# A change to a kernel

A Trainium2 kernel in raw Bass. Each change is traced through the code before it is run; then its result is given, and at the end why.

## The inputs

From the reference program:

~~~python
D_MODEL = 1024
BATCH = 1
SEQ = 256
DEPTH = 2
HEAD_DIM = 64
GRID_W = 64
Q_BLOCK = 128
EPS = 1e-6
NEG_BIG = -1e30
F_MIN = 1e-6
A_HEADS = 6
A_KV_HEADS = 2
ROPE_THETA = 10000.0
B_HEADS = 4
B_KEY_DIM = 64
B_CHUNK = 64
C_HEADS = 6
C_KV_HEADS = 2
C_BRANCHES = ((128, 1), (512, 4), (2048, 16))
D_FF = 2816
CONV_W = 3
A_W = A_HEADS * HEAD_DIM
B_W = B_HEADS * HEAD_DIM
B_K = B_HEADS * B_KEY_DIM
C_W = C_HEADS * HEAD_DIM
MIX_W = A_W + B_W + C_W
SPLITS = (A_W, A_KV_HEADS * HEAD_DIM, A_KV_HEADS * HEAD_DIM,
          B_K, B_K, B_K, B_W, B_W,
          C_W, C_KV_HEADS * HEAD_DIM, C_KV_HEADS * HEAD_DIM)
IN_W = sum(SPLITS)
CONV_CH = 512
CONV_K = 3
FOX_HEADS = 8
FOX_WIDTH = FOX_HEADS * HEAD_DIM
EVEN_IN = 3 * CONV_CH + 3 * FOX_WIDTH + FOX_HEADS
NSA_GROUPS = 4
NSA_HPG = 4
NSA_HEADS = NSA_GROUPS * NSA_HPG
NSA_WIDTH = NSA_HEADS * HEAD_DIM
NSA_KV = NSA_GROUPS * HEAD_DIM
CMP_LEN = 32
CMP_STRIDE = 16
SLC_LEN = 64
SLC_TOPN = 16
WINDOW = 512
SLC_QCHUNK = 16
def setup_inputs(seed=0):
    out = dict(first_inputs(seed))
    for name, value in second_inputs(seed + 1).items():
        if name != "x":
            out[name + "_2"] = value
    return out
def setup_inputs(seed=0):
    import zlib
    import numpy as np
    out = dict(_drawn_inputs(seed))
    spreads = {}
    factors = {'norm_g': 4.089,
     'a_q_norm': 8.0,
     'a_k_norm': 8.0,
     'b_out_norm': 8.0,
     'c_q_norm': 8.0,
     'c_k_norm': 8.0,
     'conv_b': 5.767,
     'ada_b_2': 5.015,
     'norm_g_2': 2.739,
     'even_q_g_2': 56.248,
     'even_k_g_2': 56.525,
     'odd_b_gate_2': 64.0,
     'odd_q_g_2': 47.817,
     'odd_k_g_2': 43.206,
     'odd_cmp_pos_2': 50.295,
     'rel_table_2': 26.28,
     'even_b_f_2': 30.912,
     'odd_cmp_w1_2': 3.312,
     'odd_cmp_w2_2': 2.738,
     'peer_w_q_2': 3.102,
     'peer_keys_2': 3.149,
     'peer_u_2': 3.807,
     'peer_v_2': 3.122}
    for name, (base, spread) in spreads.items():
        noise = np.random.default_rng([zlib.crc32(name.encode()), seed]).standard_normal(out[name].shape)
        drawn = base * np.exp(spread * noise) if base else spread * noise
        out[name] = jnp.asarray(drawn.astype(out[name].dtype))
    for name, factor in factors.items():
        out[name] = (out[name] * factor).astype(out[name].dtype)
    return out
~~~

## The kernel

This version passes the check below. Parts that the changes do not touch are left out, as marked.

~~~python
import math
from contextlib import ExitStack
import numpy as np
import concourse.bass as bass
from concourse import mybir
F32 = mybir.dt.float32
U32 = mybir.dt.uint32
ALU = mybir.AluOpType
ACT = mybir.ActivationFunctionType
AX = mybir.AxisListType
P = 128
D = 1024
T = 256
HD = 64
DC = D // P
TT = T // P
DEPTH = 2
# ... lines 18 to 20 left out
FF = 2816
FC = FF // P
GRID_W = 64
# ... lines 24 to 30 stand in the diff
PH, NK, TOPK = 8, 128, 16
U_IN, U_OUT, U_UP, U_DOWN = 22, DC, 2 * FC, FC
U_LAYER = U_IN + U_OUT + U_UP + U_DOWN
U_FOX = 25 + DC
U_NSA = 21 + 8 + DC
U_PQ = DC
B_FOX = DEPTH * U_LAYER
B_PEER = (B_FOX + U_FOX + U_PQ, B_FOX + U_FOX + U_PQ + 2 * NK + U_NSA + U_PQ)
B_NSA = B_PEER[0] + 2 * NK
NG = NK // RING
def columns():
    at, n = {}, 0
# ... lines 43 to 53 left out
        at[name] = n
# ... lines 55 to 63 left out
N_CONST = _n
# ... lines 65 to 131 left out
def lay_out(x):
    A = np.asarray
# ... lines 134 to 136 left out
    xT = g["x"][0].T.reshape(DC, P, T).transpose(1, 0, 2)
# ... lines 138 to 182 left out
    for l in range(DEPTH):
# ... lines 184 to 193 left out
        rows = g["w_out"][l].reshape(16, HD, D)
# ... lines 195 to 227 left out
    rows = g["odd_w_out_2"][0].reshape(16, HD, D)
# ... lines 229 to 245 left out
def build(nc, io, out):
    ctx = ExitStack()
    with ctx:
        sb = lambda name, shape, dt=F32: ctx.enter_context(nc.sbuf_tensor(name, shape, dt))
        sems = {}
        def sem(name):
            if name not in sems:
                sems[name] = ctx.enter_context(nc.semaphore(name))
            return sems[name]
        ring = sb("ring", [P, RING, DC, P])
        xT = sb("xT", [P, DC, T])
        hT = sb("hT", [P, DC, T])
        consts = sb("consts", [P, N_CONST])
        params = sb("params", [P, N_COL])
        mod = sb("mod", [P, 2 * DEPTH, 6, DC])
        gscale = sb("gscale", [P, 2 * DEPTH, 2, DC])
        std = sb("std", [P, T])
        rstd = sb("rstd", [P, T])
        epsc = sb("epsc", [P, 1])
        sums = sb("sums", [P, 4, 2])
# ... lines 266 to 271 stand in the diff
            n = int(np.prod(shape))
            v = arena[:, top[0]:top[0] + n]
            top[0] += n
            assert top[0] <= 128 * T, top[0]
            if len(shape) == 1:
                return v
            names = "abcde"[:len(shape)]
            return v.rearrange(f"p ({' '.join(names)}) -> p {' '.join(names)}", **dict(zip(names[1:], shape[1:])))
        const = lambda name: consts[:, CONST[name][0]:CONST[name][1]]
        ident, ones, blk, rot = const("ident"), const("ones"), const("blk"), const("rot")
        cos, sin, iota, half, lvl = const("cos"), const("sin"), const("iota"), const("half"), const("lvl")
        sel8 = const("sel8").rearrange("p (h m) -> p h m", h=8)
        cmask = const("cmask").rearrange("p (t n) -> p t n", t=TT)
        def col(name, l=None, k=0, n=1):
# ... lines 286 to 292 stand in the diff
        lmask = mixc[:, N_ALIBI:N_ALIBI + N_LM].rearrange("p (l t) -> p l t", l=7)
        causal = mixc[:, N_ALIBI + N_LM:]
        common = top[0]
        mixT = place(DC, T)
        sq = place(DC, T)
        levels = top[0]
        dl = place(2, 4, T)
        eq, ek = place(2, 4, T), place(2, 4, T)
        after_levels, top[0] = top[0], levels
# ... lines 302 to 307 left out
        top[0] = after_levels
        mixers = top[0]
# ... lines 310 to 321 left out
        first_end = top[0]
        top[0] = mixers
# ... lines 324 to 329 stand in the diff
        rsF = place(8, T)
        kzF = place(4, 2, T)
        vF = place(4, TT, 2, P)
        cum, lsig, fzero = place(T), place(T), place(T)
        top[0] = mixers
# ... lines 335 to 340 left out
        top[0] = 0
# ... lines 342 to 351 left out
        gates = place(TT, 48)
# ... lines 353 to 356 left out
        acts_g = arena[:, :].rearrange("p (g k t) -> p g k t", k=RING, t=T)
        top[0] = NK // 2 * T
# ... lines 359 to 370 left out
        chosen = place(TT, 3, PH, TOPK)
        gsum = place(TT, PH)
        chT = sb("chT", [P, 3, T])
        keysb = sb("keysb", [P, 2 * NK])
# ... lines 375 to 381 stand in the diff
        PTb = lambda u: lev[1][:, 512 * (u % 2):512 * (u % 2) + 512].rearrange("p (h c q) -> p h c q", h=2, c=2)
        job = {}
        NATT = 12
# ... lines 385 to 387 left out
        for l in range(DEPTH):
            plan(("norm", 2 * l), 1)
            plan(("in", l), U_IN // 2)
# ... lines 391 to 431 left out
        def units_of(l):
            us = []
            for q, kz, v, al, o in ((rawA, kzA, vA, None, 0), (rawC, kzC, vC, alibi, 5)):
                for p in range(3):
                    for t in range(TT):
                        b = None if al is None else al[:, p::3, window(t)]
                        us.append(Unit(q[:, p, t * P:(t + 1) * P], kz, v, b, mixT[:, o + p, t * P:(t + 1) * P]))
            return us
# ... lines 440 to 444 left out
        def nsa_units():
            us = []
            for c in range(8):
                g2, j = c // 4, c % 4
                for t in range(TT):
                    for br in range(2):
                        at = (8 * g2 + j) * 3 + 1 + br
                        us.append(Unit(rawQ[:, c, t * P:(t + 1) * P], kzN[:, br, g2], vN[:, br, g2],
                                       bias[:, 2 * c:2 * c + 2, :] if t else bias[:, 2 * c:2 * c + 2, P:T],
                                       mixT[:, c, t * P:(t + 1) * P], gate=gates[:, t, at:at + 13:12],
                                       pre=(Vc[:, g2, j], pcT[:, t, g2]) if br == 0 else None,
                                       first=br == 0, last=br == 1))
            return us
# ... lines 458 to 463 stand in the diff
            def seq(ins, signal=chain, value=None):
                if value is None:
                    n[signal] = n.get(signal, 0) + 1
                    ins.then_inc(sem(signal), 1)
                    eng.wait_ge(sem(signal), n[signal])
                else:
                    ins.then_inc(signal, 1)
                    eng.wait_ge(signal, value)
# ... lines 472 to 489 stand in the diff
                    sp.wait_ge(sem("units_used"), u - RING + 1)
# ... lines 491 to 507 stand in the diff
                    groups = src[p].rearrange("(g k) p n -> g k p n", k=RING)
                    with sp.Fori(0, NG) as g:
                        for k in range(RING):
                            sp.wait_ge(sem("units_used"), g * RING + (base + k - RING + 1))
                            sp.dma_start(ring[:, (base + k) % RING].rearrange("p (o c) n -> p o (c n)", o=1),
                                         groups[bass.ds(g, 1), k].rearrange("o p n -> p o n"))\
                                .then_inc(sem(f"unit_in{(base + k) % RING}"), 16)
            sp.dma_start(keysb[:, :], io["small"][:, 2 * P:4 * P]).then_inc(sem("keys_in"), 16)
            sp.dma_start(w2bd[:, :, :].rearrange("p a m -> p (a m)"), io["small"][:, 0:2 * P]).then_inc(sem("w2_in"), 16)
            for k in range(U_FOX + U_PQ):
                load_unit(io["stream_fox"][k], B_FOX + k)
            load_experts(0)
            for k in range(U_NSA + U_PQ):
                load_unit(io["stream_nsa"][k], B_NSA + k)
                if k == 0:
                    sp.wait_ge(sem("sums_y"), 1)
                    sp.dma_start(relc, io["rel"]).then_inc(sem("rel_in"), 16)
                    sp.dma_start(keysb[:, :], io["small"][:, 4 * P:6 * P]).then_inc(sem("keys_in"), 16)
            load_experts(1)
            sp.wait_ge(sem("x_ready"), 8)
            sp.dma_start(out, xT[:, :, :]).then_inc(sem("out_written"), 16)
            sp.wait_ge(sem("out_written"), 16)
        @ex.tensor
        def _(pe):
            state = {"unit": -1, "pending": False}
            def mm(o, lhsT, rhs, start=True, stop=True, signal=None, **kw):
                ins = nc.tensor.matmul(o, lhsT, rhs, start=start, stop=stop, **kw)
                if signal is not None:
                    ins.then_inc(signal, 1)
                elif state["pending"]:
                    ins.then_inc(sem("units_used"), 1)
                    state["pending"] = False
            def next_unit():
# ... lines 541 to 544 left out
                pe.wait_ge(sem(f"unit_in{u % RING}"), 16 * (u // RING + 1))
# ... lines 546 to 574 left out
            def level(l, k):
# ... lines 576 to 578 left out
                if l > 0 and k < 2:
                    pe.wait_ge(sem("pt_ready"), l * NATT)
# ... lines 581 to 591 left out
            def attention(name, us, u0):
# ... lines 593 to 632 left out
            pe.wait_ge(sem("consts_in"), 16)
            for l in range(DEPTH):
# ... lines 635 to 670 left out
                pe.wait_ge(*freed("att", l, NATT - 1))
                pe.wait_ge(*freed("att", l, NATT - 2))
# ... lines 673 to 682 left out
                for k in range(4):
                    b = open_job("down", l, k)
                    for j in range(2):
                        for c in range(FC):
                            at = (2 * k + j) * FC + c
                            if at % 8 == 0:
                                w = next_unit()
                            if k == 0 and j == 0:
                                pe.wait_ge(sem("z_ready"), l * FC + c + 1)
                            mm(b[:, j * T:(j + 1) * T], w[:, at % 8], zT[:, c], c == 0, c == FC - 1,
                               filled("down", l, k)[0] if j and c == FC - 1 else None)
            def scores_of_keys(p):
                pe.wait_ge(sem("keys_in"), 16 * (p + 1))
                for k in range(4):
                    b = open_job("pq", p, k)
                    tile_T(b, 0, hT, None, first=k == 0, h0=8 * (5 + 2 * p))
                    tile_T(b, 1, hT, filled("pq", p, k)[0])
# ... lines 700 to 706 left out
                        mm(b[:, j * T:(j + 1) * T], qP[:, h, (k // 4) * P:(k // 4 + 1) * P], keysb[:, :],
                           signal=filled("ps", p, k)[0] if j else None)
            def experts(p):
# ... lines 710 to 719 stand in the diff
                            for c in range(DC):
                                ins = nc.tensor.matmul(banks[k // 2][:, (k % 2) * T:(k % 2 + 1) * T],
                                                       ring[:, u % RING, c], hT[:, c], start=c == 0, stop=c == DC - 1)
                                if c == 0:
# ... lines 724 to 762 stand in the diff
                state["pending"] = False
            def mm_(o, lhsT, rhs, signal=None):
                ins = nc.tensor.matmul(o, lhsT, rhs, start=True, stop=True)
                if signal is not None:
                    ins.then_inc(signal, 1)
# ... lines 768 to 882 left out
        def _(act):
            seq = counter(act, "act_chain")
            A = nc.scalar.activation
            def wait(*sv):
                act.wait_ge(*sv)
            def norm(o):
                if o:
                    wait(sem("x_ready"), o)
                A(sq, xT[:, :, :], ACT.Square).then_inc(sem("sq_ready"), 1)
# ... lines 892 to 895 left out
                for c in range(DC):
                    wait(sem("h_scaled"), 8 * o + c + 1)
                    A(hT[:, c], hT[:, c], ACT.Identity, bias=mod[:, l, 3 * w, c:c + 1]).then_inc(sem("h_ready"), 1)
            def drain(dst, *j):
                wait(*filled(*j))
                A(dst, bank_of(*j)[:, :], ACT.Copy).then_inc(freed(*j)[0], 1)
            def roots(dst, name, l, n):
                for i in range(n):
                    wait(*filled(name, l, i))
                    A(dst[:, 2 * i:2 * i + 2], bank_of(name, l, i)[:, :].rearrange("p (a t) -> p a t", a=2), ACT.Sqrt,
                      bias=epsc[:, :], scale=1.0 / HD).then_inc(freed(name, l, i)[0], 1)
# ... lines 907 to 919 left out
            def attention(name, us, u0):
                n, jobs = len(us), 0
                ends = []
                mids = 0
                for un in us:
                    if un.last:
                        ends.append(filled(*name, jobs))
                        jobs += 1
                    else:
                        mids += 1
                        ends.append((sem("pv_mid"), mids))
                for step in range(n + 2):
                    if step < n:
                        u, nk = u0 + step, keys_of(us[step])
                        wait(sem("max_ready"), u + 1)
                        if u >= 3:
                            wait(sem("pt_filled"), u - 2)
                        for hh in range(2):
                            A(pr[:, u % 3, hh, 0:nk], sc[:, u % 2, hh, 0:nk], ACT.Exp, bias=nmax[:, u % 4, hh:hh + 1],
                              accum_out=sums[:, u % 4, hh:hh + 1]).then_inc(sem("exp_ready"), 1)
                    if 0 <= step - 2 < n:
                        u = u0 + step - 2
                        nc_ = keys_of(us[step - 2]) // P
                        wait(sem("pt_filled"), u + 1)
                        if step - 2 >= 2:
                            wait(*ends[step - 4])
                        A(pt[:, u % 2, :, 0:nc_], PTb(u)[:, :, 0:nc_], ACT.Copy).then_inc(sem("pt_ready"), 1)
            def experts(p):
# ... lines 948 to 955 left out
                if p == 0:
                    act.sem_inc(sem("act_freed"), 4)
                def gelu(g0, g1):
                    with act.Fori(g0, g1) as g:
                        for k in range(4):
# ... lines 961 to 970 stand in the diff
                        .then_inc(sem("chosen_T"), 1)
# ... lines 972 to 985 stand in the diff
                wait(sem("f_ready"), l + 1)
                A(C2, fk, ACT.Ln).then_inc(sem("logf"), 1)
                drain(qB[:, 0:2], "in", l, 2)
                drain(qB[:, 2:4], "in", l, 3)
                for k in range(4, 11):
                    if k < 6:
                        drain(rawA[:, 2 * (k - 4):2 * (k - 4) + 2], "in", l, k)
                    elif k < 8:
                        drain(rawC[:, 2 * (k - 6):2 * (k - 6) + 2], "in", l, k)
                    elif k == 8:
                        wait(*filled("in", l, k))
                        b = bank_of("in", l, k)
                        for i, v in enumerate((vA, vC)):
                            for hh in range(2):
                                src = b[:, i * T:(i + 1) * T].rearrange("p (t c) -> p t c", t=TT)[:, :, hh * HD:(hh + 1) * HD]
                                ins = A(v[:, :, hh, hh * HD:(hh + 1) * HD], src, ACT.Copy)
                                last = i == 1 and hh == 1
                                ins.then_inc(freed("in", l, k)[0] if last else sem("act_free"), 1)
                    elif k == 9:
                        wait(*filled("in", l, k))
                        b = bank_of("in", l, k)
                        for i in range(2):
                            for hh in range(2):
                                src = b[:, i * T:(i + 1) * T].rearrange("p (t c) -> p t c", t=TT)[:, :, hh * HD:(hh + 1) * HD]
                                ins = A(vB[:, :, 2 * i + hh, hh * HD:(hh + 1) * HD], src, ACT.Copy)
                                last = i == 1 and hh == 1
                                ins.then_inc(freed("in", l, k)[0] if last else sem("vz_ready") if i == 1 and hh == 0 else sem("act_free"), 1)
# ... lines 1013 to 1033 left out
                act.sem_inc(freed("ob", l, 0)[0], 1)
                wait(*filled("statB", l, 0))
                A(rsq[:, 0:2], bank_of("statB", l, 0)[:, :].rearrange("p (a t) -> p a t", a=2), ACT.Sqrt,
                  bias=epsc[:, :], scale=1.0 / HD).then_inc(freed("statB", l, 0)[0], 1)
                A(gB, gB, ACT.Silu).then_inc(sem("gate_silu"), 1)
                norm(2 * l + 1)
                for k in range(FC):
# ... lines 1041 to 1044 left out
                    for hh in range(2):
                        n = hh * FC + k
                        A(cv[:, g % 4, hh], bank_of("up", l, k)[:, hh * T:(hh + 1) * T], ACT.Identity,
                          bias=col("cb", l, n), scale=col("cw1", l, n)).then_inc(sem("conv_mid"), 1)
                    if k:
# ... lines 1050 to 1053 left out
                        A(sa[:, gp % 2], cv[:, gp % 4, 0], ACT.Silu).then_inc(sem("a_silu"), 1)
                gp = l * FC + FC - 1
                wait(*freed("up", l, FC - 1))
                wait(sem("z_ready"), gp - 1)
                A(sa[:, gp % 2], cv[:, gp % 4, 0], ACT.Silu).then_inc(sem("a_silu"), 1)
# ... lines 1059 to 1083 left out
            A(lsig, lsig, ACT.Exp, scale=-1.0).then_inc(sem("f_e"), 1)
# ... lines 1085 to 1116 left out
            A(gates, gates, ACT.Exp).then_inc(sem("g_exp"), 1)
            for kv in range(2):
# ... lines 1119 to 1123 left out
                if kv == 0:
                    act.sem_inc(sem("hid_ready"), 1)
# ... lines 1126 to 1132 left out
            act.sem_inc(sem("kcsq_ready"), 1)
# ... lines 1134 to 1150 left out
            A(kcrs, bank_of("statK", 0)[:, 0:2 * N_CMP].rearrange("p (c n) -> p c n", c=2), ACT.Sqrt, bias=epsc[:, :],
              scale=1.0 / HD).then_inc(freed("statK", 0)[0], 1)
# ... lines 1153 to 1161 left out
        def _(pool):
            G = nc.gpsimd
            seq = counter(pool, "pool_chain")
            def attention(name, us, u0):
                for k in range(len(us)):
                    u = u0 + k
                    pool.wait_ge(sem("rinv_ready"), u + 1)
                    if u >= 3:
                        pool.wait_ge(sem("pt_filled"), u - 2)
                    for hh in range(2):
                        ins = G.tensor_scalar(dg[:, u % 3, hh], ident, rinv[:, u % 4, hh:hh + 1], None, ALU.mult)
                        ins.then_inc(sem("diag_ready") if hh else sem("diag_half"), 1)
            pool.wait_ge(sem("consts_in"), 16)
            for l in range(DEPTH):
                for k in range(8):
                    pool.wait_ge(sem("decays"), (l * 8 + k + 1) * 4)
                    pool.wait_ge(sem("keys_ready"), l + 1)
                    G.tensor_tensor(ek[:, k % 2], ek[:, k % 2], fk, ALU.mult).then_inc(sem("keys_decayed"), 1)
                attention(("att", l), units_of(l), l * NATT)
                for k in range(FC):
                    g = l * FC + k
                    pool.wait_ge(sem("a_silu"), g + 1)
                    G.tensor_tensor(zT[:, k], sa[:, g % 2], cv[:, g % 4, 1], ALU.mult).then_inc(sem("z_ready"), 1)
# ... lines 1185 to 1202 stand in the diff
        @ex.vector
        def _(dve):
            V = nc.vector
            seq = counter(dve, "dve_chain")
            def wait(*sv):
                dve.wait_ge(*sv)
            ada_n = [0]
# ... lines 1210 to 1218 stand in the diff
            def mods(l, a, b):
                m = mod[:, l, a:b]
                seq(V.tensor_tensor(m, m, col("bada", l, a * DC, (b - a) * DC).rearrange("p (a c) -> p a c", c=DC), ALU.add))
                for w in range(2):
                    if a <= 3 * w + 1 < b:
                        g = col(f"ng{w + 1}", l, 0, DC) if l < DEPTH else col("png", None, ((l - DEPTH) * 2 + w) * DC, DC)
                        seq(V.tensor_scalar(gscale[:, l, w], mod[:, l, 3 * w + 1], 1.0, None, ALU.add))
                        seq(V.tensor_tensor(gscale[:, l, w], gscale[:, l, w], g, ALU.mult))
            def norm(o):
                l, w = o // 2, o % 2
                wait(*freed("norm", o, 0))
                seq(V.reciprocal(rstd[:, :], std[:, :]))
# ... lines 1231 to 1238 stand in the diff
                        n = 2 * k + j
                        ins = V.scalar_tensor_tensor(out=xT[:, n], in0=b[:, j * T:(j + 1) * T],
                                                     scalar=mod[:, l, which, n:n + 1], in1=xT[:, n],
                                                     op0=ALU.mult, op1=ALU.add)
                        if j == 1:
                            ins.then_inc(freed(*name, k)[0], 1)
                        else:
# ... lines 1246 to 1257 stand in the diff
                        if b is None:
                            seq(V.tensor_scalar(sc[:, u % 2], S(u), SCALE, None, ALU.mult), "scores_read")
                        else:
                            seq(V.scalar_tensor_tensor(out=sc[:, u % 2, :, 0:nk], in0=S(u)[:, :, 0:nk], scalar=SCALE, in1=b,
                                                       op0=ALU.mult, op1=ALU.add), "scores_read")
                        seq(V.tensor_reduce(nmax[:, u % 4], sc[:, u % 2, :, 0:nk], AX.X, ALU.max))
                        seq(V.tensor_scalar(nmax[:, u % 4], nmax[:, u % 4], -1.0, None, ALU.mult), "max_ready")
                    if 0 <= step - 1 < n:
                        u = u0 + step - 1
                        wait(sem("exp_ready"), 2 * (u + 1))
                        if u >= 4:
                            wait(sem("diag_ready"), u - 3)
                        gate = us[step - 1].gate
                        if gate is None:
                            seq(V.reciprocal(rinv[:, u % 4], sums[:, u % 4]), "rinv_ready")
                        else:
                            seq(V.reciprocal(rinv[:, u % 4], sums[:, u % 4]))
                            seq(V.tensor_tensor(rinv[:, u % 4], rinv[:, u % 4], gate, ALU.mult), "rinv_ready")
                    if 0 <= step - 4 < n and us[step - 4].last:
                        j = (*name, jobs)
                        jobs += 1
                        wait(*filled(*j))
                        seq(V.tensor_copy(us[step - 4].out, bank_of(*j)[:, 0:P]), *freed(*j))
# ... lines 1281 to 1294 left out
            seq(V.tensor_scalar(lbt[:, 6:8], lbt[:, 4:6], -1.0, 1.0, ALU.mult, ALU.add))
            wait(sem("c_silu"), 1)
            do_ada(16)
# ... lines 1298 to 1306 stand in the diff
                    wait(sem("consts_in"), 16)
                for k in range(2):
                    wait(*filled("in", l, k))
# ... lines 1310 to 1312 left out
                    dve.sem_inc(sem("fx_ready"), 1)
# ... lines 1314 to 1326 left out
                wait(sem("mixc_in"), 16)
# ... lines 1328 to 1366 left out
                seq(V.tensor_scalar(kzA[:, 0], rawA[:, 3], half[:, 0:1], None, ALU.mult))
                seq(V.tensor_scalar(kzA[:, 1], rawA[:, 3], half[:, 1:2], None, ALU.mult), "qkA")
# ... lines 1369 to 1371 left out
                                           op0=ALU.mult, op1=ALU.mult))
                seq(V.scalar_tensor_tensor(out=kzC[:, 0], in0=rawC[:, 3], scalar=col("ck_lo", l), in1=rsq[:, 3],
# ... lines 1374 to 1385 stand in the diff
                    g = l * FC + k
                    wait(sem("conv_mid"), 2 * (g + 1))
                    b = bank_of("up", l, k)
                    for hh in range(2):
                        n = hh * FC + k
# ... lines 1391 to 1395 left out
                                                     in1=c[:, 0:T - 1], op0=ALU.mult, op1=ALU.add)
                        if hh:
# ... lines 1398 to 1408 stand in the diff
                for hh, g in enumerate((lo, hi)):
                    last = V.scalar_tensor_tensor(out=dst[:, :, hh], in0=raw, scalar=g, in1=rs, op0=ALU.mult, op1=ALU.mult)
# ... lines 1411 to 1413 left out
            def choose(p):
                for t in range(TT):
# ... lines 1416 to 1435 left out
                    g = chosen[:, t, 2]
# ... lines 1437 to 1440 left out
                    for s in range(2):
                        at = caf[:, t, s].rearrange("p h r -> p (h r)").unsqueeze(2).broadcast_to([P, PH * TOPK, TOPK])
                        io16 = iota[:, 0:TOPK].unsqueeze(1).broadcast_to([P, PH * TOPK, TOPK])
                        seq(V.tensor_tensor(hit, io16, at, ALU.is_equal))
# ... lines 1445 to 1450 stand in the diff
                    seq(V.tensor_tensor(g, g, gsum[:, t].unsqueeze(2).broadcast_to([P, PH, TOPK]), ALU.mult), "chosen")
# ... lines 1452 to 1485 stand in the diff
                                               scalar=mod[:, 2 + p, 5, c:c + 1], in1=xT[:, c], op0=ALU.mult, op1=ALU.add))
                dve.sem_inc(sem("x_ready"), 1)
# ... lines 1488 to 1521 left out
            dve.sem_inc(sem("vF_ready"), 1)
# ... lines 1523 to 1539 left out
            dve.sem_inc(sem("vN_ready"), 1)
# ... lines 1541 to 1546 left out
            dve.sem_inc(sem("Vc_ready"), 1)
# ... lines 1548 to 1558 left out
            dve.sem_inc(sem("kzc_ready"), 1)
# ... lines 1560 to 1582 left out
INPUTS = ("xT_in", "params", "consts", "mixer_consts", "rel", "c_rows", "ada", "small",
          "stream_first", "stream_fox", "stream_nsa", "peer_u", "peer_v")
def kernel(**inputs):
# ... lines 1586 to 1589 left out
    io = {n: nc.dram_tensor("in_" + n, arrays[n].shape, F32, kind="ExternalInput").ap() for n in INPUTS}
# ... lines 1591 to 1594 left out
~~~

## The check

Each version is built for the chip and then run in the instruction-level simulator with its race detector on. The run must end, and the outputs must be finite and agree with the reference within bounds. A version can fail by a data race, a semaphore race, a deadlock, NaN or inf, wrong values, a read of memory that it has not written, or a refusal by the build. The simulator fills memory that was never written with NaN and refuses most reads of bytes that still belong to an earlier tile.

## Change 1, to the kernel above

~~~diff
--- before.py
+++ after.py
@@ -24,7 +24,7 @@
 SCALE = HD ** -0.5
 UNIT = 1024
 RING = 8
-ADA_RING = 2
+ADA_RING = 4
 ADA = 6 * DC
 N_CMP, CMP_LEN, CMP_STRIDE = 15, 32, 16
 NSA_H, REL_BUCKETS, REL_MAX = 16, 32, 128
@@ -266,6 +266,7 @@
         nmax = sb("nmax", [P, 4, 2])
         rinv = sb("rinv", [P, 4, 2])
         lbt = sb("lbt", [P, 8, 4])
+        extra = sb("extra", [P, 2 * UNIT])
         arena = sb("arena", [P, 128 * T])
         top = [0]
         def place(*shape):
@@ -286,7 +287,7 @@
             at = COL[name if l is None else (name, l)] + k
             return params[:, at:at + n]
         crow = place(2, D)
-        ada = place(ADA_RING, D)
+        ada = place(2, D)
         junk = place(D)
         mixc = place(N_ALIBI + N_LM + N_CAUSAL)
         alibi = mixc[:, 0:N_ALIBI].rearrange("p (h x) -> p h x", h=6)
@@ -324,6 +325,11 @@
         zT = place(FC, T)
         cv = place(4, 2, T)
         sa = place(2, T)
+        top[0] = levels
+        ada_first = [place(D) for _ in range(6)]
+        top[0] = mixers
+        ada_first += [place(D) for _ in range(10)]
+        ada_slot = lambda n: ada_first[n] if n < 16 else (ada[:, n % 4] if n % 4 < 2 else extra[:, (n % 2) * D:(n % 2 + 1) * D])
         top[0] = mixers
         cbT, prod, cmid = place(4, T), place(4, T), place(4, T)
         rawF = place(8, T)
@@ -375,7 +381,9 @@
         w2bd = sb("w2bd", [P, 2, P])
         turn = sb("turn", [P, 2, 4])
         zero = sb("zero", [P, P])
-        hot = hT[:, :, :].rearrange("p (b o g) t -> p b o (g t)", b=2, o=2)
+        hot_r = extra[:, 0:8 * P].rearrange("p (b x) -> p b x", b=2)
+        hot_c = extra[:, 8 * P:12 * P].rearrange("p (b x) -> p b x", b=2)
+        HALF = NK // 2
         banks = [ctx.enter_context(nc.psum_tensor(f"bank{i}", [P, 512], F32)) for i in range(4)]
         lev = [ctx.enter_context(nc.psum_tensor(f"lev{i}", [P, 1024], F32)) for i in range(2)]
         S = lambda u: lev[0][:, 512 * (u % 2):512 * (u % 2) + 512].rearrange("p (h k) -> p h k", h=2)
@@ -458,6 +466,7 @@
         keys_of = lambda un: un.bias.shape[-1] if un.bias is not None else T
         A0, F0, N0 = 0, DEPTH * NATT, DEPTH * NATT + 8
         N_ATT = N0 + 32
+        ADA_TURNS = [[24] + [2] * FC + [7] * 4, [24] + [2] * FC + [7] * 4]
         ex = ctx.enter_context(nc.Block())
         def counter(eng, chain):
             n = {}
@@ -472,18 +481,18 @@
             return seq
         @ex.sync
         def _(sp):
-            sp.dma_start(consts[:, :], io["consts"]).then_inc(sem("consts_in"), 16)
+            sp.dma_start(crow[:, 0], io["c_rows"][:, 0]).then_inc(sem("c_in"), 16)
             sp.dma_start(params[:, :], io["params"]).then_inc(sem("params_in"), 16)
-            sp.dma_start(crow, io["c_rows"]).then_inc(sem("c_in"), 16)
-            sp.dma_start(xT[:, :, :], io["xT_in"]).then_inc(sem("x_in"), 16)
             ada_n = [0]
             def load_ada(k):
                 for _ in range(min(k, 4 * ADA - ada_n[0])):
                     n = ada_n[0]
-                    if n >= ADA_RING:
+                    if n >= 16 + ADA_RING:
                         sp.wait_ge(sem("ada_used"), n - ADA_RING + 1)
-                    sp.dma_start(ada[:, n % ADA_RING, :], io["ada"][n // ADA, n % ADA])\
-                        .then_inc(sem(f"ada_in{n % ADA_RING}"), 16)
+                    elif n >= 16:
+                        sp.wait_ge(sem("ada_used"), 16)
+                    arrived = sem(f"ada_first{n // 2}") if n < 16 else sem(f"ada_in{n % ADA_RING}")
+                    sp.dma_start(ada_slot(n), io["ada"][n // ADA, n % ADA]).then_inc(arrived, 16)
                     ada_n[0] += 1
             def load_unit(src, u):
                 if u >= RING:
@@ -491,17 +500,25 @@
                 sp.dma_start(ring[:, u % RING].rearrange("p c n -> p (c n)"), src)\
                     .then_inc(sem(f"unit_in{u % RING}"), 16)
             load_ada(16)
-            sp.dma_start(mixc, io["mixer_consts"]).then_inc(sem("mixc_in"), 16)
+            sp.dma_start(xT[:, :, :], io["xT_in"]).then_inc(sem("x_in"), 16)
+            sp.dma_start(consts[:, :], io["consts"]).then_inc(sem("consts_in"), 16)
             for l in range(DEPTH):
+                turns = iter(ADA_TURNS[l][1:])
                 for k in range(U_LAYER):
-                    u = l * U_LAYER + k
-                    load_unit(io["stream_first"][u], u)
-                    if l == 0 and k < 8:
-                        load_ada(4)
-                    if k >= U_IN + U_OUT and k < U_IN + U_OUT + U_UP and k % 2:
-                        load_ada(3 if l == 0 else 4)
-                    if k == U_LAYER - 1 and l == 1:
-                        load_ada(4 * ADA - ada_n[0])
+                    load_unit(io["stream_first"][l * U_LAYER + k], l * U_LAYER + k)
+                    if l == 0 and k == 3:
+                        sp.dma_start(mixc, io["mixer_consts"]).then_inc(sem("mixc_in"), 16)
+                    if l == 0 and k == 4:
+                        sp.dma_start(crow[:, 1], io["c_rows"][:, 1]).then_inc(sem("c_in"), 16)
+                    if k == U_IN + U_OUT - 1:
+                        load_ada(ADA_TURNS[l][0])
+                    at = k - (U_IN + U_OUT)
+                    if at >= 6 and at % 2 == 0 and at < U_UP + 6:
+                        load_ada(next(turns))
+                    elif at >= U_UP + 6:
+                        load_ada(next(turns, 0))
+                for n in turns:
+                    load_ada(n)
             def load_experts(p):
                 for side, src in enumerate((io["peer_u"], io["peer_v"])):
                     base = B_PEER[p] + side * NK
@@ -710,10 +727,22 @@
                 base = B_PEER[p]
                 for k in range(4):
                     pe.wait_ge(*freed("ps", p, 4 + k))
-                def inputs(g0, g1):
+                def gates_of(half, g, k, bank):
+                    q = (2 * p + half) * (T // 4) + k
+                    g8 = (g - (NG // 2 if half == 0 else 0)) * RING
+                    pe.wait_ge(sem("hot_rows"), g8 + (q + 1))
+                    pe.wait_ge(sem("hot_cols"), g8 + (q + 1))
+                    pe.wait_ge(sem("gates_used"), g8 + (q + 1))
+                    for t in range(4):
+                        ins = nc.tensor.matmul(bank[:, t * HALF:(t + 1) * HALF], hot_r[:, k % 2, t * P:(t + 1) * P],
+                                               hot_c[:, k % 2, t * HALF:(t + 1) * HALF], start=True, stop=True)
+                    ins.then_inc(sem("gates_filled"), 1)
+                def inputs(g0, g1, gates):
                     with pe.Fori(g0, g1) as g:
                         for k in range(RING):
                             u = base + k
+                            if gates:
+                                gates_of(0, g, k, lev[k % 2])
                             pe.wait_ge(sem(f"unit_in{u % RING}"), g * 16 + 16 * (u // RING + 1))
                             if k % 2 == 0:
                                 pe.wait_ge(sem("act_freed"), g * 4 + (p * 4 * NG + k // 2 + 1))
@@ -724,39 +753,36 @@
                                     ins.then_inc(sem("units_used"), 1)
                                 if c == DC - 1 and k % 2:
                                     ins.then_inc(sem("act_filled"), 1)
-                inputs(0, NG // 2)
+                inputs(0, NG // 2, False)
                 for t in range(TT):
                     pe.wait_ge(sem("chosen"), p * TT + t + 1)
                     for o in range(3):
                         mm_(lev[t][:, o * P:(o + 1) * P], chosen[:, t, o].rearrange("p h r -> p (h r)"), ident,
                             sem("chosen_filled") if o == 2 else None)
-                inputs(NG // 2, NG)
+                pe.wait_ge(sem("chosen_T"), (p + 1) * TT)
+                inputs(NG // 2, NG, True)
+                pe.wait_ge(sem("gates_used"), (2 * p + 1) * (T // 4) + 2)
                 pe.wait_ge(sem("act_freed"), (p + 1) * 4 * NG + 4)
-                with pe.Fori(0, T // 8) as g:
-                    for k in range(2):
-                        pe.wait_ge(sem("hot_rows"), g * 2 + (p * T // 4 + k + 1))
-                        pe.wait_ge(sem("hot_cols"), g * 2 + (p * T // 4 + k + 1))
-                        pe.wait_ge(sem("gates_used"), g * 2 + (p * T // 4 + k + 1))
-                        for t in range(4):
-                            ins = nc.tensor.matmul(banks[k][:, t * P:(t + 1) * P], hot[:, k, 0, t * P:(t + 1) * P],
-                                                   hot[:, k, 1, t * P:(t + 1) * P], start=True, stop=True)
-                        ins.then_inc(sem("gates_filled"), 1)
-                pe.wait_ge(sem("chosen_T"), (p + 1) * TT)
                 for b in range(4):
                     nc.tensor.matmul(lev[b // 2][:, (b % 2) * 512:(b % 2 + 1) * 512], zero[:, :], consts[:, 0:512],
                                      start=True, stop=True)
-                pe.wait_ge(sem("gates_used"), (p + 1) * T // 4 + 2)
-                base = B_PEER[p] + NK
-                with pe.Fori(0, NG) as g:
-                    for k in range(RING):
-                        u = base + k
-                        pe.wait_ge(sem(f"unit_in{u % RING}"), g * 16 + 16 * (u // RING + 1))
-                        for c in range(DC):
-                            ins = nc.tensor.matmul(lev[c // 4][:, (c % 4) * T:(c % 4 + 1) * T], ring[:, u % RING, c],
-                                                   acts_g[:, bass.ds(g, 1), k], start=False, stop=True,
-                                                   skip_group_check=True)
-                            if c == 0:
-                                ins.then_inc(sem("units_used"), 1)
+                base2 = B_PEER[p] + NK
+                def outputs(g0, g1, gates):
+                    with pe.Fori(g0, g1) as g:
+                        for k in range(RING):
+                            u = base2 + k
+                            if gates:
+                                gates_of(1, g, k, banks[k % 2])
+                            pe.wait_ge(sem(f"unit_in{u % RING}"), g * 16 + 16 * (u // RING + 1))
+                            for c in range(DC):
+                                ins = nc.tensor.matmul(lev[c // 4][:, (c % 4) * T:(c % 4 + 1) * T], ring[:, u % RING, c],
+                                                       acts_g[:, bass.ds(g, 1), k], start=False, stop=True,
+                                                       skip_group_check=True)
+                                if c == 0:
+                                    ins.then_inc(sem("units_used"), 1)
+                outputs(0, NG // 2, True)
+                pe.wait_ge(sem("gates_used"), (2 * p + 2) * (T // 4) + 2)
+                outputs(NG // 2, NG, False)
                 nc.tensor.matmul(lev[1][:, 512:1024], zero[:, :], consts[:, 0:512], start=False, stop=True,
                                  skip_group_check=True).then_inc(sem("sums_y"), 1)
                 state["unit"] += 2 * NK
@@ -961,10 +987,11 @@
                             act.wait_ge(sem("act_filled"), g * 4 + (p * 4 * NG + k + 1))
                             A(acts_g[:, bass.ds(g, 1), 2 * k:2 * k + 2], banks[k][:, :]
                               .rearrange("p (o a t) -> p o a t", o=1, a=2), ACT.Gelu_apprx_tanh).then_inc(sem("act_freed"), 1)
+                gelu(0, NG // 2 - 2)
                 for t in range(TT):
                     wait(sem("gate_diff"), p * TT + t + 1)
                     A(chosen[:, t, 2], chosen[:, t, 2], ACT.Exp).then_inc(sem("gate_exp"), 1)
-                gelu(0, NG // 2)
+                gelu(NG // 2 - 2, NG // 2)
                 for t in range(TT):
                     wait(sem("chosen_filled"), p * TT + t + 1)
                     A(chT[:, :, t * P:(t + 1) * P], lev[t][:, 0:3 * P].rearrange("p (o q) -> p o q", o=3), ACT.Copy)\
@@ -972,14 +999,16 @@
                 gelu(NG // 2, NG)
             wait(sem("eps_set"), 1)
             wait(sem("c_in"), 16)
-            seq(A(crow, crow, ACT.Silu), "c_silu")
+            seq(A(crow[:, 0], crow[:, 0], ACT.Silu), "c_silu")
             wait(sem("params_in"), 16)
             wait(sem("lb_max"), 1)
             A(lbt[:, 2:4], lbt[:, 2:4], ACT.Exp).then_inc(sem("lb_exp"), 1)
             wait(sem("x_in"), 16)
             for l in range(DEPTH):
                 norm(2 * l)
-                wait(sem("consts_in"), 16)
+                if l == 0:
+                    wait(sem("c_in"), 32)
+                    A(crow[:, 1], crow[:, 1], ACT.Silu).then_inc(sem("c_silu"), 1)
                 for k in range(2):
                     wait(sem("fx_ready"), 2 * l + k + 1)
                     A(fk[:, 2 * k:2 * k + 2], fk[:, 2 * k:2 * k + 2], ACT.Exp).then_inc(sem("f_exp"), 1)
@@ -1185,18 +1214,20 @@
             attention(("attF",), fox_units(), F0)
             def hot_columns(p):
                 pool.wait_ge(sem("chosen_T"), (p + 1) * TT)
-                pool.wait_ge(sem("act_filled"), (p + 1) * 4 * NG)
                 cols = chT[:, 1].rearrange("p (g k t) -> p g k t", k=2, t=4)
-                with pool.Fori(0, T // 8) as g:
-                    for k in range(2):
-                        pool.wait_ge(sem("gates_used"), g * 2 + (p * T // 4 + k + 1))
-                        pool.sem_inc(sem("pool_step"), 1)
-                        G.tensor_copy(turn[:, k:k + 1], cols[:, bass.ds(g, 1), k]).then_inc(sem("turn"), 1)
-                        pool.wait_ge(sem("turn"), g * 2 + (p * T // 4 + k + 1))
-                        pool.sem_inc(sem("pool_step"), 1)
-                        for t in range(4):
-                            ins = G.tensor_scalar(hot[:, k, 1, t * P:(t + 1) * P], iota, turn[:, k, t:t + 1], None, ALU.is_equal)
-                        ins.then_inc(sem("hot_cols"), 1)
+                for half in range(2):
+                    q = (2 * p + half) * (T // 4)
+                    with pool.Fori(0, T // 8) as g:
+                        for k in range(2):
+                            pool.wait_ge(sem("gates_used"), g * 2 + (q + k + 1))
+                            pool.sem_inc(sem("pool_step"), 1)
+                            G.tensor_copy(turn[:, k:k + 1], cols[:, bass.ds(g, 1), k]).then_inc(sem("turn"), 1)
+                            pool.wait_ge(sem("turn"), g * 2 + (q + k + 1))
+                            pool.sem_inc(sem("pool_step"), 1)
+                            for t in range(4):
+                                ins = G.tensor_scalar(hot_c[:, k, t * HALF:(t + 1) * HALF], iota[:, half * HALF:(half + 1) * HALF],
+                                                      turn[:, k, t:t + 1], None, ALU.is_equal)
+                            ins.then_inc(sem("hot_cols"), 1)
             hot_columns(0)
             attention(("attN",), nsa_units(), N0)
             hot_columns(1)
@@ -1210,9 +1241,14 @@
             def do_ada(k):
                 for _ in range(min(k, 4 * ADA - ada_n[0])):
                     n = ada_n[0]
-                    wait(sem(f"ada_in{n % ADA_RING}"), 16 * (n // ADA_RING + 1))
+                    if n < 16:
+                        wait(sem(f"ada_first{n // 2}"), 32)
+                    else:
+                        wait(sem(f"ada_in{n % ADA_RING}"), 16 * ((n - 16) // ADA_RING + 1))
+                    if n == DEPTH * ADA:
+                        wait(sem("c_silu"), 2)
                     l, ch = n // ADA, n % ADA
-                    seq(V.tensor_tensor_reduce(out=junk, in0=ada[:, n % ADA_RING], in1=crow[:, l // DEPTH], scale=1.0,
+                    seq(V.tensor_tensor_reduce(out=junk, in0=ada_slot(n), in1=crow[:, l // DEPTH], scale=1.0,
                                                scalar=0.0, op0=ALU.mult, op1=ALU.add,
                                                accum_out=mod[:, l, ch // DC, ch % DC:ch % DC + 1]), "ada_used")
                     ada_n[0] += 1
@@ -1231,8 +1267,9 @@
                 for c in range(DC):
                     V.scalar_tensor_tensor(out=hT[:, c], in0=xT[:, c], scalar=gscale[:, l, w, c:c + 1], in1=rstd[:, :],
                                            op0=ALU.mult, op1=ALU.mult).then_inc(sem("h_scaled"), 1)
-            def residual(name, l, which):
+            def residual(name, l, which, beside=(0, 0, 0, 0)):
                 for k in range(4):
+                    do_ada(beside[k])
                     wait(*filled(*name, k))
                     b = bank_of(*name, k)
                     for j in range(2):
@@ -1246,12 +1283,13 @@
                             ins.then_inc(sem("x_half"), 1)
                 wait(*freed(*name, 3))
                 dve.sem_inc(sem("x_ready"), 1)
-            def attention(name, us, u0):
+            def attention(name, us, u0, beside=0):
                 n, jobs = len(us), 0
                 for step in range(n + 4):
                     if step < n:
                         u = u0 + step
                         b, nk = us[step].bias, keys_of(us[step])
+                        do_ada(beside)
                         wait(sem("scores_filled"), u + 1)
                         if u >= 2:
                             wait(sem("exp_ready"), 2 * (u - 1))
@@ -1298,9 +1336,6 @@
             mods(0, 0, 2)
             for l in range(DEPTH):
                 norm(2 * l)
-                if l == 0:
-                    do_ada(32)
-                    mods(0, 2, 6)
                 for z in (vA, vC, vB, Cx[:, :, 0:1]):
                     seq(V.memset(z, 0.0))
                 if l == 0:
@@ -1374,12 +1409,14 @@
                                            op0=ALU.mult, op1=ALU.mult))
                 seq(V.scalar_tensor_tensor(out=kzC[:, 1], in0=rawC[:, 3], scalar=col("ck_hi", l), in1=rsq[:, 3],
                                            op0=ALU.mult, op1=ALU.mult), "qkC")
-                attention(("att", l), units_of(l), l * NATT)
+                attention(("att", l), units_of(l), l * NATT, ADA_TURNS[l][0] // NATT)
                 wait(*freed("statB", l, 0))
                 seq(V.reciprocal(rsq[:, 0:2], rsq[:, 0:2]))
                 seq(V.scalar_tensor_tensor(out=oB, in0=oB, scalar=col("bo", l), in1=rsq[:, 0:2], op0=ALU.mult, op1=ALU.mult))
                 wait(sem("gate_silu"), l + 1)
                 seq(V.tensor_tensor(mixT[:, 3:5], oB, gB, ALU.mult), "mixB")
+                if l == 0:
+                    mods(0, 2, 5)
                 residual(("out", l), l, 2)
                 norm(2 * l + 1)
                 for k in range(FC):
@@ -1398,11 +1435,12 @@
                             seq(fin, freed("up", l, k)[0], freed("up", l, k)[1])
                         else:
                             seq(fin)
-                    do_ada(3 if l == 0 else 4)
+                    do_ada(ADA_TURNS[l][1 + k])
+                if l == 0:
+                    mods(0, 5, 6)
+                residual(("down", l), l, 5, ADA_TURNS[l][1 + FC:])
                 if l == 0:
                     mods(1, 0, 6)
-                residual(("down", l), l, 5)
-            do_ada(4 * ADA - ada_n[0])
             mods(2, 0, 6)
             mods(3, 0, 6)
             def k_norms(dst, raw, rs, lo, hi):
@@ -1445,6 +1483,8 @@
                         h4 = hit.rearrange("p (h r) a -> p h r a", h=PH)
                         seq(V.tensor_tensor(h4, h4, sif[:, t, :, s].unsqueeze(2).broadcast_to([P, PH, TOPK, TOPK]), ALU.mult))
                         seq(V.tensor_reduce(chosen[:, t, s].rearrange("p h r -> p (h r)"), hit, AX.X, ALU.add))
+                for t in range(TT):
+                    g = chosen[:, t, 2]
                     wait(sem("gate_exp"), p * TT + t + 1)
                     seq(V.tensor_reduce(gsum[:, t], g, AX.X, ALU.add))
                     seq(V.reciprocal(gsum[:, t], gsum[:, t]))
@@ -1452,34 +1492,38 @@
             def experts(p):
                 choose(p)
                 wait(sem("chosen_T"), (p + 1) * TT)
-                wait(sem("act_freed"), 4 + (p + 1) * 4 * NG)
                 if p == 0:
                     dve.sem_inc(sem("gates_used"), 2)
                 def rows(k, of):
                     for t in range(4):
-                        ins = V.tensor_scalar(hot[:, k, 0, t * P:(t + 1) * P], iota, of(0, t), of(2, t), ALU.is_equal, ALU.mult)
+                        ins = V.tensor_scalar(hot_r[:, k, t * P:(t + 1) * P], iota, of(0, t), of(2, t), ALU.is_equal, ALU.mult)
                     ins.then_inc(sem("hot_rows"), 1)
-                def weigh(k, dst):
-                    V.tensor_tensor(dst, banks[k][:, :].rearrange("p (o t j) -> p o t j", o=1, t=4), dst, ALU.mult)\
-                        .then_inc(sem("gates_used"), 1)
-                n0 = p * T // 4
-                by_token = arena[:, :].rearrange("p (j g k t) -> p g k t j", j=NK, k=2, t=4)
-                rows(0, lambda o, t: chT[:, o, t:t + 1])
                 odd = chT[:, :, 0:T - 8].rearrange("p o (g k t) -> p o g k t", k=2, t=4)
                 even = chT[:, :, 8:T].rearrange("p o (g k t) -> p o g k t", k=2, t=4)
-                with dve.Fori(0, T // 8 - 1) as g:
-                    dve.wait_ge(sem("gates_used"), g * 2 + (n0 + 2))
-                    rows(1, lambda o, t: odd[:, o, bass.ds(g, 1), 1, t])
-                    dve.wait_ge(sem("gates_filled"), g * 2 + (n0 + 1))
-                    weigh(0, by_token[:, bass.ds(g, 1), 0])
-                    rows(0, lambda o, t: even[:, o, bass.ds(g, 1), 0, t])
-                    dve.wait_ge(sem("gates_filled"), g * 2 + (n0 + 2))
-                    weigh(1, by_token[:, bass.ds(g, 1), 1])
-                rows(1, lambda o, t: chT[:, o, T - 4 + t:T - 3 + t])
-                dve.wait_ge(sem("gates_filled"), n0 + T // 4 - 1)
-                weigh(0, by_token[:, T // 8 - 1:T // 8, 0])
-                dve.wait_ge(sem("gates_filled"), n0 + T // 4)
-                weigh(1, by_token[:, T // 8 - 1:T // 8, 1])
+                for half in range(2):
+                    q = (2 * p + half) * (T // 4)
+                    bank = (lev, banks)[half]
+                    by_token = arena[:, half * HALF * T:(half + 1) * HALF * T]\
+                        .rearrange("p (j g k t) -> p g k t j", j=HALF, k=2, t=4)
+                    def weigh(k, dst):
+                        V.tensor_tensor(dst, bank[k][:, 0:4 * HALF].rearrange("p (o t j) -> p o t j", o=1, t=4), dst, ALU.mult)\
+                            .then_inc(sem("gates_used"), 1)
+                    wait(sem("act_freed"), 4 + p * 4 * NG + (half + 1) * 2 * NG)
+                    rows(0, lambda o, t: chT[:, o, t:t + 1])
+                    with dve.Fori(0, T // 8 - 1) as g:
+                        dve.wait_ge(sem("gates_used"), g * 2 + (q + 2))
+                        rows(1, lambda o, t: odd[:, o, bass.ds(g, 1), 1, t])
+                        dve.wait_ge(sem("gates_filled"), g * 2 + (q + 1))
+                        weigh(0, by_token[:, bass.ds(g, 1), 0])
+                        dve.wait_ge(sem("gates_used"), g * 2 + (q + 3))
+                        rows(0, lambda o, t: even[:, o, bass.ds(g, 1), 0, t])
+                        dve.wait_ge(sem("gates_filled"), g * 2 + (q + 2))
+                        weigh(1, by_token[:, bass.ds(g, 1), 1])
+                    rows(1, lambda o, t: chT[:, o, T - 4 + t:T - 3 + t])
+                    dve.wait_ge(sem("gates_filled"), q + T // 4 - 1)
+                    weigh(0, by_token[:, T // 8 - 1:T // 8, 0])
+                    dve.wait_ge(sem("gates_filled"), q + T // 4)
+                    weigh(1, by_token[:, T // 8 - 1:T // 8, 1])
                 wait(sem("sums_y"), p + 1)
                 for c in range(DC):
                     seq(V.scalar_tensor_tensor(out=xT[:, c], in0=lev[c // 4][:, (c % 4) * T:(c % 4 + 1) * T],
~~~

### Trace

1. Hunks in order.
- `ADA_RING` goes 2 to 4.
- `extra` is a new `[P, 2048]` fp32 buffer. `ada` stays at 2 rows.
- `ada_first` lays 6 rows at `levels` and 10 at `mixers`. `ada_slot` maps n to a row.
- `hot` in hT becomes `hot_r` and `hot_c` in `extra`. `HALF` is 64.
- `ADA_TURNS` lists how many ada rows each moment consumes.
- SP: crow is split in two DMAs on `c_in`. `ada_first{n//2}` semaphores appear, and ada loads are re-placed among the unit loads.
- PE, ACT, Pool and DVE: the experts' gate products are split into halves, in `lev` then `banks`. The Exp of gates moves.
- ACT: crow Silu is split, and a `consts_in` wait goes.
- DVE: `do_ada` moves into attention, the FC loop and `residual`. `mods` calls are split.

2. Space. `extra` adds 8 KiB per partition. arena (128), ring (32), xT, hT and extra (8 each) make 184 KiB, against about 208 usable by the Trainium skill (SBUF). The widths of `consts` and `params` are left out, so the total cannot be formed.

3. First 16 ada rows. dl, eq and ek take 3 × 2048 = 6144 elements, exactly six rows of 1024, so the ten rows at `mixers` do not touch them. `sq` lies before `levels`, so ACT's first Square does not hit them. DVE consumes all 16 before `norm(0)`, and each goes through `seq`. Later writers there on other engines depend on hT, which follows `h_scaled`; DVE's own memsets follow its `seq` wait on each row. Each pair has one semaphore and DVE waits 32, the full count of both DMAs. This closes.

4. Ring rows. n=16 waits `ada_used` 16 and lands in `ada[:, 0]`. n=18 and 19 land in extra 0 and 1. n=20 waits 17, so n=16 has been consumed. DVE waits `16 * ((n - 16) // 4 + 1)`, 16 for n=16 and 32 for n=20, on `ada_in0`. Names and counts agree.

5. `c_in`. Can ACT's `wait(sem("c_in"), 16)` be met by the second crow DMA? SP issues crow 0, params, 16 ada rows, xT, consts, units 0 to 3, mixc, unit 4 and then crow 1. None of these waits, since u < 8. The Trainium skill (DMA) says two DMAs in flight on one semaphore can fill each other's count, and that completion is not FIFO. So nothing printed orders crow 0's completion before crow 1's increments. This is a possible semaphore race. It depends on whether the detector judges by ordering or by what arrives; many transfers lie between the two.

6. Coverage of `mods`. Consumption is 16, then 24 in attention (12 units × 2), giving 40: `mods(0, 2, 5)` needs 40. The FC loop adds 44, giving 84, and `mods(0, 5, 6)` needs 48. `mods(1, 0, 6)` needs 96, and 84 + 28 = 112. n=96 waits `c_silu` 2, which ACT gives in its first layer. This is in order.

7. Can SP's ordering block? At k=29 it loads unit 29, then rows 16 to 39. n=39 waits `ada_used` 36. DVE consumes two per attention step, and attention uses no new unit; the eight out units are already in. This passes.

8. Up phase. Turns of 2 fall at `at` = 6, 8, ..., 48, which is 22 calls and exhausts the twos. Turn j loads n = 40+2j and 41+2j, with the larger wait 38+2j, meaning DVE finished turns 0 to j-2. Up job j-2 needs units up to at = 2j-3, loaded long before. DVE's turn k needs SP past at = 6+2k, whose unit load needs 29+2k units used. By then PE has used 32+2k. The middle trip j=10 (at=26) waits 58, met after turn 8. No block here.

9. Down phase: `elif at >= U_UP + 6` gives the sevens at at = 50, 51, 52 and 53. Rows are 84-90, 91-97, 98-104 and 105-111. DVE's side is
`do_ada(beside[k])` then `wait(*filled(*name, k))`.
- at=50: n=90 waits 87. DVE in k=0 consumes before waiting on PE, so this is met.
- at=51: n=97 waits 94, so DVE must be in k=1, after `filled("down", 0)`. Job 0 covers weight blocks 0 to 43, using `next_unit` at 0, 8, ..., 40. That is six units, at = 44 to 49, all loaded. DVE enters k=1 and consumes 91-97, so `ada_used` = 98.
- at=52: unit 52 is loaded first. n=98 to 101 wait 95 to 98, met. n=102 waits `n - ADA_RING + 1` = 99.

10. Who brings `ada_used` to 99? Only DVE consuming n=98, in `residual` k=2. Before that, k=1 must pass `filled("down", 1)`. Job 1 covers blocks `(2 * k + j) * FC + c` = 44 to 87. `if at % 8 == 0: w = next_unit()` fires at 48, 56, 64, 72 and 80, so it needs down units 6 to 10. Down unit i is SP's at = 44+i, so units 9 and 10 are at = 53 and 54.
SP stands inside `load_ada(7)` at at=52 and has loaded only down units 0 to 8. PE waits at block 72 on `unit_in` for unit 9. DVE waits for job 1. SP waits for DVE. That is a cycle.

11. Can another path break it? `load_unit` and `load_ada` are on one SP stream in program order. `ada_used` is incremented only by `do_ada`'s `seq`. PE signals job 1 only at its last matmul (`j and c == FC - 1`). The stream has exactly FC = 22 down units (8 × 22 / 8), so the numbering is fixed. With layer 0 counts 16+24+44+14 = 98, the wait for 99 never ends, whatever the timing.

12. Experts, briefly. `hot_r` is 2 × 512 and `hot_c` is 2 × 256, filling 1536 of `extra`'s 2048. In half 0 the gates go to `lev` while inputs fill `banks`; in half 1 they go to `banks` while `lev` accumulates. `gates_used` starts at 2 and rises 64 per half, matching `q + k + 1`. Nothing contradicts there.

13. Weighing. The cycle in layer 0's down projection holds on every schedule: SP on `ada_used` 99, DVE on `filled("down", 1)`, PE on down unit 9. The shared `c_in` count is an earlier but only possible semaphore race. The forecast is a hang in the first layer, with the semaphore race as runner-up.

Verdict before the run: it deadlocks (chance of passing: 4 in 100).

### Result

The version failed with a semaphore race.

~~~text
SemaphoreRace: SP (I-78) increments semaphore 100:c_in from 16 to 32 and is not ordered after Activation (I-7202)'s wait for it >= 16, which can be met by SP (I-52) (incremented it to 16) and also by this update: on hardware the wait may pass after either.
~~~

## Trying a fix

Step 5 found this: I-52 is the crow 0 load, I-78 the crow 1 load, and I-7202 ACT's wait for 16 on `c_in`. Giving each of these two loads its own semaphore cures it. Steps 9 to 11's cycle also stands, so the sevens must follow the down units that DVE's earlier jobs need.

~~~diff
--- before.py
+++ after.py
@@ -510,5 +510,5 @@
                         sp.dma_start(mixc, io["mixer_consts"]).then_inc(sem("mixc_in"), 16)
                     if l == 0 and k == 4:
-                        sp.dma_start(crow[:, 1], io["c_rows"][:, 1]).then_inc(sem("c_in"), 16)
+                        sp.dma_start(crow[:, 1], io["c_rows"][:, 1]).then_inc(sem("c_late"), 16)
                     if k == U_IN + U_OUT - 1:
                         load_ada(ADA_TURNS[l][0])
@@ -516,6 +516,6 @@
                     if at >= 6 and at % 2 == 0 and at < U_UP + 6:
                         load_ada(next(turns))
-                    elif at >= U_UP + 6:
-                        load_ada(next(turns, 0))
+                    elif at in (U_UP + 6, U_UP + 7, U_UP + 10, U_UP + 16):
+                        load_ada(next(turns))
                 for n in turns:
                     load_ada(n)
@@ -1008,5 +1008,5 @@
                 norm(2 * l)
                 if l == 0:
-                    wait(sem("c_in"), 32)
+                    wait(sem("c_late"), 16)
                     A(crow[:, 1], crow[:, 1], ACT.Silu).then_inc(sem("c_silu"), 1)
                 for k in range(2):
~~~

`c_in` and `c_late` each get one load and one wait for 16. The sevens move to `at` 50, 51, 54 and 60. Row 102's wait for 99 needs job 1, whose last unit is 54; row 109's wait for 106 needs job 2, whose last unit is 60. Both are loaded by then. Layer 1 has only 12 rows left, which the first two turns carry. One semaphore is added. A fault in the split gate products or in left-out lines may still be hidden. Chance of passing: 80 in 100.

The patched version deadlocked.

~~~text
DeadlockException: Deadlock detected!
simulate(): machine quiescent with 60 timeline(s) still parked — deadlock:
  core 0 I-125: parked on SemWait { wait: SyncWait { sync_type: semaphore, id: 122, ant_name: Some("units_used"), wait_mode: sem_ge_imm, wait_value: Some(22), wait_reg: None }, receive_overhead_ns: 0 }
  core 0 I-14064: parked on DeviceAcquire { device: Engine { engine: DVE, component: WAIT_STAGE }, role: OTHER, parts: DeviceParts { mask: 65535, mode: 0 } }
  core 0 I-1655: parked on DeviceAcquire { device: Engine { engine: PE, component: WAIT_STAGE }, role: OTHER, parts: DeviceParts { mask: 65535, mode: 0 } }
  core 0 I-1655: parked on SemWait { wait: SyncWait { sync_type: semaphore, id: 155, ant_name: Some("scores_read"), wait_mode: sem_ge_imm, wait_value: Some(1), wait_reg: None }, receive_overhead_ns: 29 }
[cut]
~~~

### A second try, on top of the first

The first race is gone and a deadlock that it hid shows, missed by step 7. In the message, cut after four entries, I-125 is likely SP's load of unit 29: it waits for `units_used` 22, from `u - RING + 1`. Passing unit 28 proved 21. PE's I-1655 waits for `scores_read` 1, which DVE gives in `attention` only after `do_ada(beside)`. Those rows, 16 and on, are loaded only behind unit 29, by `if k == U_IN + U_OUT - 1:`. In `mm`, a pending increment rides on a matmul without a signal, and likely only the next `next_unit` makes it pending, so count 22 likely comes after attention. A repair can issue the 24 rows before the wait for 22. After unit 28 is enough: its wait for 21 was met, and every input unit is then loaded. Layer 1 has the same slip, with 118, and the same line mends both.

~~~diff
--- before.py
+++ after.py
@@ -511,5 +511,5 @@
                     if l == 0 and k == 4:
                         sp.dma_start(crow[:, 1], io["c_rows"][:, 1]).then_inc(sem("c_late"), 16)
-                    if k == U_IN + U_OUT - 1:
+                    if k == U_IN + U_OUT - 2:
                         load_ada(ADA_TURNS[l][0])
                     at = k - (U_IN + U_OUT)
~~~

Rows 16 to 19 need only `ada_used` 16; the later ones follow DVE's two rows per attention step, and row 39 needs 36. Unit 29 comes after them, and only the output projection needs it. In the up and down phases the unit waits hold even if PE's count lags by one: unit 80 needs 73 of 74, unit 90 needs 83 of 85. The split gate products have not yet run, and are the main remaining risk. Chance of passing: 77 in 100.

The patched version passed the check.

The run confirms both cures in the simulator; it was not run on a chip. Loading the 24 rows one unit earlier breaks the attention cycle, and the change keeps its aim. If count 22 comes only after attention, unit 29 gives up nothing, since its load could not start before that count; two of the four down turns come later. Why count 22 comes late was a guess at left-out lines, labelled likely. The hunk that moved the sevens was never tested alone.

## Why change 1 failed

The rule for the race: when a wait counts a DMA's increment, another DMA's increment on that semaphore that the wait does not count must be ordered after that wait, or after the increments that it counts; otherwise the wait can pass before the data it stands for has landed. Before the change one DMA loaded `crow`, so 16 meant the whole buffer.

A chip could be harmed. The DMA page says up to 16 engines finish independently, and records stale partitions when two DMAs in flight shared a semaphore. `Silu` could then read `crow[:, 0]` before it has fully landed.

The rule for the deadlock: on an in-order stream, a load that a consumer needs must not stand behind a wait that can be met only by work, on any engine, that itself depends on that load. Before the change attention consumed no ada rows, so it needed nothing that stood behind the out units on SP's stream.

The trace in hindsight. Step 5 found the pair, but left it "possible", asking whether the detector judges "by ordering or by what arrives". The message judges by ordering: it names a wait that two different increments can meet. Many transfers in between do not order anything.

Step 13 then put the deadlock first as certain on every schedule. It called the semaphore race earlier, but did not let that decide the ranking. The `c_in` wait stands before `for l in range(DEPTH)` on Activation, and the second increment falls at `k == 4`; the blocked `ada_used` wait comes in the down projection.

Step 7 is false in its "This passes": the run of the first try stopped there. It said that "the eight out units are already in", but did not ask whether unit 29's own wait for `units_used` 22 could be met before attention, which needs the rows loaded behind that unit.

The recount supports the cycle of steps 9 to 11, but no run reached it unmended: the first try moved the sevens before any run got that far. Step 13 also put the hang in the wrong place: change 1 already has the rows behind unit 29, so even without the race it would stop in attention, before the down projection. In the patched version down unit 10 (`at` = 54) is loaded before the third seven, and down unit 16 (`at` = 60) before the fourth.

To carry over. When one load is split into two DMAs on the same semaphore, check every wait for the smaller count: unless the second DMA is ordered after that wait, or after the increments that the wait counted, it is a race however many transfers lie between. When loads are moved along an in-order stream, check the waits of all the loads in front of them as well as their own. When two faults are found, place each in program order before ranking them.
